# A change to a kernel

A Trainium2 kernel in raw Bass. Each change is traced through the code before it is run; then its result is given, and at the end why.

## The inputs

From the reference program:

~~~python
D_MODEL = 1024
BATCH = 1
SEQ = 256
DEPTH = 2
N_MIXERS = 2
N_POOL_LAYERS = (DEPTH + 1) // 2
N_ATTN_LAYERS = DEPTH // 2
ALPHA = (2.0 * DEPTH) ** 0.25
BETA = (8.0 * DEPTH) ** -0.25
LN_EPS = 1e-5
POOL_WINDOWS = (2, 4, 8, 16)
N_GROUPS = len(POOL_WINDOWS)
GROUP_W = D_MODEL // N_GROUPS
HEAD_DIM = 64
N_HEADS = D_MODEL // (2 * HEAD_DIM)
V_DIM = 2 * HEAD_DIM
D_ATTN = N_HEADS * V_DIM
Q_BLOCK = 128
NUM_BUCKETS = 32
MAX_EXACT = NUM_BUCKETS // 2
MAX_DISTANCE = 128
D_FF = ((int(math.ceil(8 * D_MODEL / 3)) + 255) // 256) * 256
DEPTH_2 = 1
N_HEADS_A = 8
N_HEADS_B = 8
D_A = N_HEADS_A * HEAD_DIM
D_B = N_HEADS_B * HEAD_DIM
N_IDX_HEADS = 8
IDX_DIM = 64
D_RNN = 512
N_RNN_BLOCKS = 8
RNN_BLOCK = D_RNN // N_RNN_BLOCKS
CONV_WIDTH = 4
LRU_C = 8.0
D_FF_2 = 4 * D_MODEL
MOBA_BLOCK = 256
MOBA_TOPK = 3
DSA_MAX_TOPK = 256
N_BUCKETS = 32
N_BRANCHES = 3
N_ATTN_HEADS = N_HEADS_A + N_HEADS_B
EPS = 1e-6
NEG = -1e30
D_IN = sum(IN_SPLITS)
_drawn_inputs = setup_inputs
def setup_inputs(seed=0):
    out = dict(first_inputs(seed))
    for name, value in second_inputs(seed + 1).items():
        if name != "x":
            out[name + "_2"] = value
    return out
def setup_inputs(seed=0):
    import zlib
    import numpy as np
    out = dict(_drawn_inputs(seed))
    spreads = {}
    factors = {'pool_scale': 4.373, 'subln_g': 5.042, 'b_r_2': 8.0, 'b_i_2': 6.576}
    for name, (base, spread) in spreads.items():
        noise = np.random.default_rng([zlib.crc32(name.encode()), seed]).standard_normal(out[name].shape)
        drawn = base * np.exp(spread * noise) if base else spread * noise
        out[name] = __import__('jax').numpy.asarray(drawn.astype(out[name].dtype))
    for name, factor in factors.items():
        out[name] = (out[name] * factor).astype(out[name].dtype)
    return out
~~~

## The kernel

This version passes the check below. Parts that the changes do not touch are left out, as marked.

~~~python
import math
from contextlib import ExitStack
import numpy as np
import concourse.bass as bass
from concourse import mybir
F32 = mybir.dt.float32
F32R = mybir.dt.float32r
ALU = mybir.AluOpType
ACT = mybir.ActivationFunctionType
P = 128
SEQ = 256
NT = SEQ // P
D = 1024
KT = D // P
# ... lines 15 to 19 left out
EPS = 1e-6
# ... lines 21 to 23 left out
HEADS = 8
# ... lines 25 to 30 left out
CT = D_RNN // P
# ... lines 32 to 65 left out
U_MLP = U_WO2 + 4
U_END = U_MLP + 2 * NCH2
# ... lines 68 to 71 left out
def lo_place(unit):
# ... lines 73 to 76 left out
    if U_MLP < unit < U_END - 1 and (unit - U_MLP) % 2:
# ... lines 78 to 81 left out
    if U_HEAD <= unit < U_HEAD + 8:
        return unit - U_HEAD
    if U_MOBA <= unit < U_MOBA + 4:
        return A_MOBA + unit - U_MOBA
    if U_DSA <= unit < U_DSA + 4:
        return A_DSA + unit - U_DSA
    return None
def mixer_turns():
    turns = []
    started, scored, applied = A_MOBA, A_MOBA, A_MOBA
    for unit in range(U_VA, U_GATE):
        apply = applied if applied < scored else None
        score = scored if scored < started else None
        applied += apply is not None
        scored += score is not None
        started += step_of(unit) is not None
        turns.append((unit, apply, score))
    assert applied == scored == started == A_END
    return turns
TURNS = mixer_turns()
# ... lines 102 to 107 stand in the diff
for _u in (*range(U_HEAD, U_HEAD + 8), *range(U_QI, U_KI + 1), *range(U_MOBA, U_GATE)):
    COPIED[_u] = len(COPIED)
CHUNKS = [(0, 0), (0, 1), (1, 0), (1, 1), (0, 2), (1, 2)]
ROWS = {}
_row = 0
for _name, _n in (("conv_b_2", 4), ("b_r_2", 4), ("b_i_2", 4), ("lru_lambda_2", 4), ("conv_w_2", 16),
                  ("subln_g", 1)):
    ROWS[_name] = (_row, _n)
    _row += _n
NROWS = _row
def buckets():
    rel = np.arange(384) - 127
    n = np.maximum(rel, 0)
    nf = np.maximum(n, 1).astype(np.float32)
    large = 16 + (np.log(nf / np.float32(16)) / np.float32(math.log(MAXD / 16)) * np.float32(16)).astype(np.int32)
    b = np.where(n < 16, n, np.minimum(large, NBUCK - 1))
    one = ((b[None] == np.arange(NBUCK)[:, None]) & (rel >= 0)[None]).astype(np.float32)
    mask = np.where(rel >= 0, 0.0, NEG).astype(np.float32)
    return np.concatenate([one, mask[None]])
def pool_matrices():
# ... lines 128 to 141 left out
def build(nc, t, out):
    with ExitStack() as ctx:
        def sb(name, shape, dt=F32):
            return ctx.enter_context(nc.sbuf_tensor(name, shape, dt))
        def sem(name):
            return ctx.enter_context(nc.semaphore(name))
# ... lines 148 to 151 left out
        x = sb("x_rows", [P, NT, D])
# ... lines 153 to 157 left out
        gb = sb("gb", [P, 3, D])
# ... lines 159 to 168 left out
        wi_s = sb("wi_s", [P, NT, IDX_HEADS])
        stats = sb("stats", [P, NT, 2, 6])
        mv = sb("mv", [P, NT, 2])
        vareps = sb("vareps", [P, 16])
        rstd = sb("rstd", [P, 16])
# ... lines 174 to 177 left out
        sumsq = sb("sumsq", [P, 2, HEADS])
# ... lines 179 to 200 left out
        nbuf = view(10240, NT, D)
        v1, o1 = view(0, NT, D), view(2048, NT, D)
# ... lines 203 to 205 left out
        v_a, v_b = view(0, NT, 512), view(1024, NT, 512)
# ... lines 207 to 213 left out
        head_scr, sq_scr = view(10240, NT, P), view(8192, NT, D)
        merged, sig, prod = view(0, KT, SEQ), view(2048, 4, SEQ), view(3072, 4, SEQ)
        banks8 = ctx.enter_context(nc.psum_tensor("bank", [P, 8, 512], F32))
        bank = [banks8[:, i, :] for i in range(8)]
# ... lines 218 to 235 left out
        x_in = [sem(f"x_in{i}") for i in range(NT)]
# ... lines 237 to 254 left out
        rows_done = sem("rows_done")
        v_link = sem("v_link")
        s_link = sem("s_link")
        var_ready = sem("var_ready")
        rstd_ready = sem("rstd_ready")
        ss_ready = sem("ss_ready")
# ... lines 261 to 286 left out
        applied = sem("applied")
        o_copied = sem("o_copied")
        o_squared = sem("o_squared")
        wi_turned = sem("wi_turned")
        dotted = sem("dotted")
        dots_relu = sem("dots_relu")
        dots_used = sem("dots_used")
        conv_ready = sem("conv_ready")
        ri_ready = sem("ri_ready")
        ri_act = sem("ri_act")
        ri_sig = sem("ri_sig")
        lru_act = sem("lru_act")
        lru_u2 = sem("lru_u2")
        lru_root = sem("lru_root")
        gelu_sq = sem("gelu_sq")
        gelu_z = sem("gelu_z")
        gelu_t = sem("gelu_t")
        yc_ready = sem("yc_ready")
        yc_rounded = sem("yc_rounded")
        y_ready = sem("y_ready")
        gate_act = sem("gate_act")
# ... lines 308 to 314 stand in the diff
            return slice(h * 512, (h + 1) * 512)
        def col(name, k=0):
            at = ROWS[name][0] + k
            return par[:, at:at + 1]
        SMALL = 16 * 4
        def cols(name, k):
            at = ROWS[name][0] + k
            return par[:, at:at + 4]
        def part(tile, slot, a):
            return tile[slot][:, :].rearrange("p (a b) -> p a b", a=a)
        def by_rows(w, k0, nk, c0, nc_):
            return w[k0 * P:(k0 + nk) * P, c0:c0 + nc_].rearrange("(k p) c -> p k c", p=P)
        def load(eng, unit, slot, parts, waits=True):
            if waits:
                eng.wait_ge(lo_done, unit - (SLOTS - 1))
            for dst, src in parts:
                eng.dma_start(dst, src).then_inc(raw_in[slot], 16)
        def halved(slot, src):
            a, b = src.shape[1:]
            dst = raw[slot][:, 0:a * b].rearrange("p (a b) -> p a b", a=a)
            return [(dst[:, h * a // 2:(h + 1) * a // 2, :], src[:, h * a // 2:(h + 1) * a // 2, :]) for h in (0, 1)]
# ... lines 336 to 341 left out
        def load_ffn(eng, f):
# ... lines 343 to 347 left out
            if u0 == 0:
                load_unit(eng, 2, by_rows(gate, 0, KT, CH, CH))
                load_unit(eng, 3, by_rows(up, 0, KT, CH, CH))
                load_unit(eng, 4, by_rows(down, 0, 2, 0, D))
# ... lines 352 to 360 left out
            load_unit(eng, u0 + 3 * NCH - 1, by_rows(down, DFF // P - 2, 2, 0, D))
        def load_mlp(eng):
# ... lines 363 to 374 left out
            load_unit(eng, U_END - 1, by_rows(down, DFF2 // P - 2, 2, 0, D))
        @block.sync
        def _(eng):
            eng.dma_start(pool_m, t["c_pool"]).then_inc(pool_m_in, 16)
            for i in range(NT):
# ... lines 380 to 383 left out
            def load_ln0():
                for r, name in enumerate(("ln_mix_g", "ln_mix_b")):
                    src = t[name].rearrange("a b -> (a b)")[0:D]
                    eng.dma_start(gb[:, r, :], src.partition_broadcast(P)).then_inc(ln0_in, 16)
# ... lines 388 to 390 left out
            for j in range(4):
                load_unit(eng, U_V + j, by_rows(w, 2 * j, 2, 2 * D, D))
            for h in range(HEADS):
                load_heads(eng, U_HEAD + h, w, h * VD, D + h * VD)
            for j in range(4):
                load_unit(eng, U_WO + j, by_rows(t["w_o"], 2 * j, 2, 0, D))
# ... lines 397 to 400 left out
            for j in range(2):
                load_unit(eng, U_QI + j, by_rows(w, 0, KT, O_QI + 256 * j, 256))
            load_unit(eng, U_KI, by_rows(w, 0, KT, O_KI, 72))
            for j in range(2):
                load_unit(eng, U_VB + j, by_rows(w, 4 * j, 4, O_VB, 512))
            for j in range(4):
                load_heads(eng, U_MOBA + j, w, O_QA + P * j, O_KA + P * j)
            for j in range(2):
                load_unit(eng, U_XC + j, by_rows(w, 0, KT, O_XC + 256 * j, 256))
            for j in range(4):
                load_heads(eng, U_DSA + j, w, O_QB + P * j, O_KB + P * j)
            for j in range(2):
                load_unit(eng, U_YC + j, by_rows(w, 0, KT, O_YC + 256 * j, 256))
            for c in range(6):
                of_half, b = CHUNKS[c]
                for j in range(2):
                    load_unit(eng, U_GATE + 3 * c + j, by_rows(w, 0, KT, O_GT + b * D + of_half * 512 + j * 256, 256))
                load_unit(eng, U_GATE + 3 * c + 2,
                          by_rows(t[("w_pa_2", "w_pb_2", "w_pc_2")[b]], 0, 4, of_half * 512, 512))
            for j in range(4):
                load_unit(eng, U_WO2 + j, by_rows(t["w_o_2"], 2 * j, 2, 0, D))
# ... lines 422 to 428 stand in the diff
        def mm(*a, **k):
            return nc.tensor.matmul(*a, skip_group_check=True, **k)
        def three(out_, w, w_rest, a, a_rest, start, stop):
            mm(out_, w, a, start=start, stop=False)
            mm(out_, w, a_rest, start=False, stop=False)
            return mm(out_, w_rest, a, start=False, stop=stop)
        def lo_part(slot, place, a):
            return lo_cells[slot][:, place:place + UW].rearrange("p (a b) -> p a b", a=a)
        def project(slot, outs, hi, lo, nk=KT, place=0):
            whi, wlo = part(w_hi, slot, nk), lo_part(slot, place, nk)
            for j, o in enumerate(outs):
                for k in range(nk):
                    c = slice(j * P, (j + 1) * P)
                    last = three(o, whi[:, k, c], wlo[:, k, c], hi[:, k, :], lo[:, k, :], k == 0, k == nk - 1)
            return last
        def apart(banks, w, cols, ks, first):
            for j, b in enumerate(banks):
                for k in ks:
                    last = mm(b[:, 0:cols], w[:, k, j * P:(j + 1) * P], x_both[:, k, 0:cols],
                              start=(first and k == 0), stop=(not first and k == KT - 1))
            return last
        def project_apart(slot, banks, place, narrow_first=False, between=None):
# ... lines 451 to 453 left out
            for n, (w, cols) in enumerate(turns):
                if n and between:
                    between()
                last = apart(banks, w, cols, range(KT), n == 0)
            return last
        def row_phase(eng, unit, rounds, begin):
            for j in range(begin, 2):
# ... lines 461 to 463 left out
                rows((unit + j) % SLOTS, acc, x_hi, x_lo, 2 * j, 2, D, False, False).then_inc(unit_done, 1)
# ... lines 465 to 467 left out
        def rows(slot, banks, hi, lo, k0, nk, width, first, final, tiles=range(NT), between=None, at=None):
            whi, wlo = (part(w, slot, nk) for w in (w_hi, w_lo))
            for i in tiles:
                for k in range(nk):
                    a, al = (v[:, k0 + k, i * P:(i + 1) * P] for v in (hi, lo))
                    start, stop = first and k == 0, final and k == nk - 1
                    cols = [slice(n * 512, (n + 1) * 512) for n in range(width // 512)]
# ... lines 475 to 478 left out
                    if between and k == (nk - 1 if at is None else at):
                        between()
# ... lines 481 to 489 left out
        def last_pair(eng, unit, first, second, ready=None, between=None):
            whi, wlo = (part(w, (unit + 1) % SLOTS, 2) for w in (w_hi, w_lo))
            hi, lo, k0 = second
            for i in range(NT):
                last = rows(unit % SLOTS, acc, *first, 2, D, False, False, (i,), None if i else between, 0)
# ... lines 495 to 500 left out
                for n in range(2):
                    c, tok = half(n), slice(i * P, (i + 1) * P)
                    for k in range(2):
                        last = three(acc[i][n], hi[:, k0 + k, tok], lo[:, k0 + k, tok], whi[:, k, c], wlo[:, k, c],
                                     False, k == 1)
                    if (i, n) != (NT - 1, 1):
                        last.then_inc(rows_done, 1)
            last.then_inc(unit_done, 1)
        def quarter_done(eng, phase, units, i, h):
            if (i, h) == (NT - 1, 1):
                eng.wait_ge(unit_done, units)
            else:
                eng.wait_ge(rows_done, 3 * phase + 2 * i + h + 1)
        acc = [[bank[0][:, :], bank[1][:, :]], [bank[2][:, :], bank[3][:, :]]]
# ... lines 515 to 530 left out
        def pe_pair(eng, p):
# ... lines 532 to 534 left out
            for h in range(2):
                for i in range(NT):
# ... lines 537 to 587 left out
        def pe_turn_hidden(eng, ready, count, b):
            eng.wait_ge(ready, count)
            for i in range(NT):
# ... lines 591 to 594 left out
        def pe_ffn(eng, f, ev, rounds, idle):
# ... lines 596 to 619 left out
            def down(i, unit, slot):
                eng.wait_ge(lo_done, unit + 1)
                eng.wait_ge(h_ready, i + (f * NCH + 1))
                rows(slot, acc, h_hi[0], h_lo[0], 0, 2, D, False, False).then_inc(unit_done, 1)
# ... lines 624 to 637 left out
        def pe_mlp(eng):
# ... lines 639 to 649 left out
            def down(i, unit, slot):
                eng.wait_ge(lo_done, unit + 1)
                eng.wait_ge(m_ready, i + 1)
                rows(slot, acc, h_hi[0], h_lo[0], 0, 2, D, False, False).then_inc(unit_done, 1)
            hi, lo = (part(w, U_MLP % SLOTS, KT) for w in (w_hi, w_lo))
            pe_norm(eng, 5, nbuf, ((0, 0), (0, 1)))
# ... lines 656 to 662 left out
            pe_norm(eng, 5, nbuf, ((1, 0), (1, 1)))
# ... lines 664 to 684 left out
            eng.wait_ge(lo_done, U_END - 1)
            eng.wait_ge(m_ready, NCH2 - 1)
            last_pair(eng, U_END - 2, (h_hi[0], h_lo[0], 0), (h_hi[1], h_lo[1], 0),
# ... lines 688 to 694 left out
        def pe_turn_probs(eng, a):
# ... lines 696 to 700 left out
            for m in range(1 if a < A_MOBA else 2):
                for b in range(3):
                    c = slice(b * P, (b + 1) * P)
                    last = nc.tensor.transpose(bank[6 + m][:, c], prob[:, m, c], ident[:, :])
            last.then_inc(turned, 1)
        def pe_score(eng, a, unit):
# ... lines 707 to 713 left out
            for m in range(2):
                s, r = bank[2 * (a % 2) + m], slice(m * DH, (m + 1) * DH)
# ... lines 716 to 718 left out
        def pe_apply(eng, a):
# ... lines 720 to 725 left out
            if a < A_MOBA:
                h = slice(a * VD, (a + 1) * VD)
# ... lines 728 to 730 left out
            else:
                v = v_a if a < A_DSA else v_b
                for m in range(2):
                    hd = 2 * ((a - A_MOBA) % 4) + m
                    o, h = bank[5][m * DH:(m + 1) * DH, :], slice(hd * DH, (hd + 1) * DH)
# ... lines 736 to 738 left out
        def pe_dots(eng, g):
            if g >= 1:
                eng.wait_ge(dots_relu, 2 * g)
            for m in range(2):
                r, s = slice(m * DH, (m + 1) * DH), bank[2 + m]
# ... lines 744 to 746 left out
        def pe_first_values(eng):
# ... lines 748 to 758 left out
            pe_norm(eng, MIX_NORM, nbuf, ((0, 0), (0, 1)))
# ... lines 760 to 766 left out
            pe_norm(eng, MIX_NORM, nbuf, ((1, 0), (1, 1)))
# ... lines 768 to 776 left out
        def pe_mixer(eng):
            score_unit = {step_of(u): u for u in range(U_QI, U_GATE)}
            for unit, apply, score_step in TURNS[2:]:
# ... lines 780 to 792 left out
                elif U_VB <= unit < U_MOBA:
# ... lines 794 to 796 left out
                    for i in range(NT):
# ... lines 798 to 801 left out
                        if (i, j) == (0, 0):
                            eng.wait_ge(proj_copied, COPIED[U_KI] + 1)
                            for n in range(NT):
# ... lines 805 to 814 left out
        def pe_gates(eng):
# ... lines 816 to 818 left out
            for c in range(CT):
                for e in range(2):
                    r = slice(e * DH, (e + 1) * DH)
# ... lines 822 to 846 left out
        def _(eng):
# ... lines 848 to 855 left out
            for h in range(2):
                mm(bank[h][:, :], warm, scale_rows[:, half(h)], start=True, stop=True)\
                    .then_inc(scale_spread, 1)
            eng.wait_ge(pool_m_in, 16)
            for i, (src, dst) in enumerate(((slice(0, P + REACH), 0), (slice(P + REACH, 2 * P + REACH), P))):
# ... lines 861 to 876 left out
            for i in range(NT):
                for g in range(NG):
# ... lines 879 to 884 left out
                    for k in range(2):
                        last = mm(acc[i][g // 2][:, (g % 2) * 256:(g % 2) * 256 + 256],
# ... lines 887 to 896 left out
            for i in range(NT):
                eng.wait_ge(x_rounded, 4 * V_NORM + 2 * i + 1)
                tile_parts(acc[i], whi, far_hi, 0, range(2), i, True)
                tile_parts(acc[i], wlo, far_hi, 0, range(2), i)
# ... lines 901 to 903 left out
                last = tile_parts(acc[i], whi, far_lo, 0, range(2), i)
            last.then_inc(unit_done, 1)
            for j in range(1, 4):
# ... lines 907 to 909 left out
                rows((U_V + j) % SLOTS, acc, far_hi, far_lo, 2 * j, 2, D, False, j == 3).then_inc(unit_done, 1)
            def open_tile(i):
                eng.wait_ge(logits_read, HEADS - 1 + i)
                for h in range(2):
                    last = mm(acc[i][h], o_hi[:, 0, 0:P], arena_h[:, 0:512], start=True, stop=True)
# ... lines 915 to 933 left out
            def wo_rows(j, i, between=None):
                return rows((U_WO + j) % SLOTS, acc, o_hi, o_lo, 2 * j, 2, D, False, False, (i,), between, 0)
# ... lines 936 to 962 left out
        def round_unit(eng, unit, slot, landed, fresh=False, indexer=False):
# ... lines 964 to 966 left out
            if indexer:
                for o, i in split_views(slot, indexer)[0]:
                    last = nc.scalar.activation(o, i, ACT.Copy)
                last.then_inc(hi_done, 2)
                return
            for h in range(2):
                c = slice(h * UW // 2, (h + 1) * UW // 2)
                nc.scalar.activation(w_hi[slot][:, c], raw[slot][:, c], ACT.Copy).then_inc(hi_done, 1)
        def rest_unit(eng, unit, slot, indexer=False, place=0):
# ... lines 976 to 980 left out
            for h in range(0 if indexer else 2):
                eng.wait_ge(hi_done, unit * 2 + (h + 1))
                c = slice(h * UW // 2, (h + 1) * UW // 2)
# ... lines 984 to 986 left out
        def s_split(eng, unit):
            if unit < U_END:
                round_unit(eng, unit, unit % SLOTS, 32 * (unit // SLOTS + 1), unit < SLOTS, unit == U_KI)
        def v_split(eng, unit):
            if unit < U_END:
                rest_unit(eng, unit, unit % SLOTS, unit == U_KI, lo_place(unit))
        def s_pair(eng, p):
            eng.wait_ge(n_turned, 4 * O_NORM + p + 1)
            nc.scalar.activation(o_hi[:, 2 * p:2 * p + 2, :], bank[7][:, :].rearrange("p (h t) -> p h t", h=2),
                                 ACT.Identity, scale=sub_gain[:, 0:1]).then_inc(x_rounded, 1)
        def s_seed_tile(eng, i, factor):
            for h in range(2):
                nc.scalar.activation(acc[i][h], x[:, i, half(h)], ACT.Copy, scale=factor).then_inc(seeded, 1)
        def s_round(eng, ev, i, h):
            count, b = quarter(ev, i, h)
            eng.wait_ge(n_turned, count)
            nc.scalar.activation(normed(ev)[0][:, 4 * h:4 * h + 4, i * P:(i + 1) * P],
                                 b[:, :].rearrange("p (k t) -> p k t", k=4), ACT.Copy).then_inc(x_rounded, 1)
        def s_rounds(eng, ev, tiles=range(NT)):
# ... lines 1006 to 1008 left out
        def s_seed(eng, n, factor):
            for i in range(NT):
                for h in range(2):
# ... lines 1012 to 1014 left out
                    nc.scalar.activation(acc[i][h], x[:, i, half(h)], ACT.Copy, scale=factor).then_inc(seeded, 1)
        def s_first_round(eng, n, b, rounded):
            eng.wait_ge(h_turned, n)
            nc.scalar.activation(h_hi[0], b[:, :].rearrange("p (a b) -> p a b", a=2), ACT.Copy).then_inc(rounded, 1)
        hidden_rows = ffn_h.rearrange("p (a b) -> p a b", a=2)
        def s_ffn(eng, f):
            u0 = U_FFN[f]
            def tanh_of(i):
                eng.wait_ge(gate_read, i + (f * NCH + 1))
                nc.scalar.activation(ffn_e.rearrange("p (a b) -> p a b", a=2), gate_sum, ACT.Tanh,
                                     scale=0.5).then_inc(tanh_done, 1)
            def first_tanh():
                eng.wait_ge(unit_done, u0 + 1)
                nc.scalar.activation(ffn_e, bank[0][:, :], ACT.Tanh, scale=0.5).then_inc(tanh_done, 1)
            def round_h(i, before, buf=0):
# ... lines 1030 to 1032 left out
                nc.scalar.activation(h_hi[buf], hidden_rows, ACT.Copy).then_inc(h_rounded, 1)
# ... lines 1034 to 1052 left out
        def s_mlp(eng):
            def round_h(i, before, buf=0):
# ... lines 1055 to 1057 left out
                nc.scalar.activation(h_hi[buf], hidden_rows, ACT.Copy).then_inc(m_rounded, 1)
# ... lines 1059 to 1080 left out
        def s_softmax(eng, a):
# ... lines 1082 to 1084 left out
            for m in range(2):
                for i, c in enumerate((slice(0, P), slice(P, 384))):
                    last = nc.scalar.activation(prob_e[:, m, c], logit[:, m, c], ACT.Exp, scale=-1.0,
                                                bias=nmax[:, m, i:i + 1], accum_out=zsum[:, m, i:i + 1])
            last.then_inc(exp_ready, 1)
        def s_out_step(eng, a):
            if a < A_MOBA:
# ... lines 1092 to 1094 left out
                for i in range(NT):
                    last = nc.scalar.activation(head_scr[:, i, :], o1[:, i, a * VD:(a + 1) * VD], ACT.Square,
                                                accum_out=sumsq[:, i, a:a + 1])
            else:
                eng.wait_ge(applied, a + 1)
                b, pr = (a - A_MOBA) // 4, (a - A_MOBA) % 4
                last = nc.scalar.activation(y_hi[:, b, pr, :], bank[5][:, 0:SEQ], ACT.Copy)
            last.then_inc(o_squared, 1)
        def s_copy_unit(eng, unit):
            eng.wait_ge(unit_done, unit + 1)
            both = bank[5 if unit in BANK5 else 4][:, :].rearrange("p (a b) -> p a b", a=2)
            if unit == U_KI:
                nc.scalar.activation(wi_t, bank[4][DH:KI_COLS, 0:SEQ], ACT.Copy)
                nc.scalar.activation(ki[0:DH, :], bank[4][0:DH, 0:SEQ], ACT.Copy)
                nc.scalar.activation(ki[DH:P, :], bank[4][0:DH, 0:SEQ], ACT.Copy).then_inc(proj_copied, 1)
# ... lines 1110 to 1118 left out
            nc.scalar.activation(dst, both, ACT.Copy).then_inc(proj_copied, 1)
        def s_dots(eng, g):
            if g == 0:
                eng.wait_ge(wi_turned, 1)
                nc.scalar.activation(wi_s[:, :, :],
                                     bank[5][:, 0:NT * IDX_HEADS].rearrange("p (a b) -> p a b", a=NT), ACT.Copy)
# ... lines 1125 to 1129 left out
        def s_mixer(eng):
            for unit, apply, score_step in TURNS:
                if apply is not None:
# ... lines 1133 to 1135 left out
                    for m in range(2):
                        last = nc.scalar.activation(prob_t[:, m, :], bank[6 + m][:, 0:384], ACT.Copy)
# ... lines 1138 to 1145 left out
                if unit in (U_VA + 1, U_VB + 1):
                    eng.wait_ge(unit_done, unit + 1)
                    v = v_a if unit < U_VB else v_b
                    for i in range(NT):
                        last = nc.scalar.activation(v[:, i, :], bank[i][:, :], ACT.Copy)
# ... lines 1151 to 1155 left out
        def s_merged(eng, h):
            eng.wait_ge(merged_ready, h + 1)
            nc.scalar.activation(x_hi[:, 4 * h:4 * h + 4, :], merged[:, 4 * h:4 * h + 4, :],
                                 ACT.Identity, scale=0.5).then_inc(merged_rounded, 1)
        def s_gates(eng):
            for c in range(6):
                for j in range(3):
                    s_split(eng, U_GATE + 3 * c + j + 2)
                    if (c, j) == (0, 0):
                        eng.wait_ge(ri_ready, 1)
                        for m, o, f, k in ((0, gr, ACT.Exp, -1.0), (1, gi, ACT.Tanh, 0.5)):
                            for n in range(CT):
                                for e in range(2):
                                    r, q = (slice(at * DH, (at + 1) * DH) for at in (e, m ^ e))
                                    src = bank[2 * e + n // 2][q, (n % 2) * 256:(n % 2) * 256 + 256]
                                    last = nc.scalar.activation(o[r, n, :], src, f, scale=k,
# ... lines 1172 to 1174 left out
                        for i in range(NT):
                            for h in range(2):
                                nc.scalar.activation(acc[i][h], x[:, i, half(h)], ACT.Copy).then_inc(seeded, 1)
                        eng.wait_ge(proj_copied, len(COPIED))
                        nc.scalar.activation(gl, yc, ACT.Square).then_inc(gelu_sq, 1)
                    if (c, j) == (1, 2):
                        eng.wait_ge(ri_sig, CT)
                        for n in range(CT):
                            nc.scalar.activation(rt[:, n, :], gr[:, n, :], ACT.Tanh, scale=lru_c[:, n:n + 1])
                            nc.scalar.activation(ra[:, n, :], gr[:, n, :], ACT.Exp, scale=lru_c[:, n:n + 1])
                            last = nc.scalar.activation(rq[:, n, :], gr[:, n, :], ACT.Exp,
                                                        scale=lru_c[:, CT + n:CT + n + 1])
                        last.then_inc(lru_act, 1)
                        eng.wait_ge(gelu_z, 1)
                        nc.scalar.activation(gl, gl, ACT.Tanh, scale=GELU_B).then_inc(gelu_t, 1)
                    if (c, j) == (2, 2):
                        eng.wait_ge(lru_u2, 1)
                        nc.scalar.activation(rt, rt, ACT.Sqrt, scale=-0.25).then_inc(lru_root, 1)
                    if (c, j) == (4, 0):
                        eng.wait_ge(yc_ready, 1)
                        nc.scalar.activation(y_hi[:, 2], yc, ACT.Copy).then_inc(yc_rounded, 1)
# ... lines 1196 to 1198 left out
                    if j < 2:
# ... lines 1200 to 1202 left out
                        nc.scalar.activation(sig[:, 2 * j:2 * j + 2, :],
                                             bank[4 + j][:, :].rearrange("p (a b) -> p a b", a=2),
                                             ACT.Tanh, scale=0.5).then_inc(gate_act, 1)
            s_merged(eng, 1)
        def s_rms(eng, n, tiles=range(NT)):
            for i in tiles:
                for h in range(2):
                    if n == 0:
                        eng.wait_ge(z_ready, 2 * i + h + 1)
                        src = x[:, i, half(h)]
                    else:
                        quarter_done(eng, 2 + n, U_MLP if n == 1 else U_END, i, h)
                        src = acc[i][h]
                    nc.scalar.activation(sq_scr[:, i, half(h)], src, ACT.Square,
                                         accum_out=sumsq[:, i, h:h + 1]).then_inc(ss_ready, 1)
        @block.scalar
        def _(eng):
# ... lines 1220 to 1227 left out
            nc.scalar.activation(nmax[:, 0, 0:1], minus_half[:, :], ACT.Copy)
            eng.wait_ge(x_in[0], 16)
            for h in range(2):
                eng.wait_ge(scale_copied, h + 1)
                nc.scalar.activation(acc[0][h], x[:, 0, half(h)], ACT.Copy, scale=ALPHA).then_inc(seeded, 1)
            for g in range(NG):
                eng.wait_ge(pooled, g + 1)
                nc.scalar.activation(pool_d[:, 2 * g:2 * g + 2, :], bank[4 + g][:, :].rearrange("p (a b) -> p a b", a=2),
                                     ACT.Copy).then_inc(pool_copied, 1)
# ... lines 1237 to 1240 left out
            nc.scalar.activation(par[:, :], bank[4][:, 0:NROWS], ACT.Copy).then_inc(small_read, 1)
            nc.scalar.activation(vec, bank[4][0:24, 64:448], ACT.Copy, scale=1.0 / SM).then_inc(small_read, 1)
# ... lines 1243 to 1254 left out
            nc.scalar.activation(sp[:, 2, :], sp[:, 1, :], ACT.Exp, scale=-1.0).then_inc(s_link, 1)
# ... lines 1256 to 1261 left out
            for i in range(NT):
                for h in range(2):
                    last = nc.scalar.activation(v1[:, i, h * 512:(h + 1) * 512], acc[i][h], ACT.Copy)
# ... lines 1265 to 1291 left out
            def scaled(i):
                eng.wait_ge(rstd_ready, 12 + 2 * i)
                for h in range(2):
                    eng.wait_ge(zg_ready, 2 * i + h + 1)
                    nc.scalar.activation(nbuf[:, i, half(h)], nbuf[:, i, half(h)], ACT.Identity,
                                         scale=rstd[:, i:i + 1]).then_inc(n_ready, 1)
            s_rms(eng, 0, (0,))
            scaled(0)
            s_rounds(eng, 4, (0,))
            s_split(eng, U_VA + 1)
            s_rms(eng, 0, (1,))
            scaled(1)
            s_rounds(eng, 4, (1,))
            s_mixer(eng)
            s_gates(eng)
            for j in range(3):
                s_split(eng, U_WO2 + j + 2)
            s_rms(eng, 1, (0,))
            s_split(eng, U_MLP + 1)
            s_rms(eng, 1, (1,))
            eng.wait_ge(unit_done, U_MLP)
# ... lines 1313 to 1318 stand in the diff
            def __call__(self, ins):
                self.n += 1
                ins.then_inc(self.s, 1)
                self.eng.wait_ge(self.s, self.n)
        V = nc.vector
        TILE_COLS = (slice(0, P), slice(P, 384))
        TABLE_COLS = (slice(P, SEQ), slice(0, SEQ))
        BACKWARDS = (slice(P - 1, None, -1), slice(SEQ - 1, None, -1))
        var_count = [0]
        def variance(out_cols, src, factor, eps):
            V.tensor_scalar(vareps[:, out_cols], src, factor, eps, ALU.mult, ALU.add).then_inc(var_ready, 1)
            var_count[0] += 1
            return var_count[0]
        def v_low(eng, ev, i, h):
            count, b = quarter(ev, i, h)
            eng.wait_ge(x_rounded, count)
            k, q = slice(4 * h, 4 * h + 4), slice(i * P, (i + 1) * P)
            src = b[:, :].rearrange("p (k t) -> p k t", k=4)
            hi, lo = normed(ev)
            V.tensor_tensor(lo[:, k, q], src, hi[:, k, q].bitcast(F32), ALU.subtract).then_inc(x_ready, 1)
        def v_pair_low(eng, p):
            eng.wait_ge(x_rounded, 4 * O_NORM + p + 1)
            h = slice(2 * p, 2 * p + 2)
            V.scalar_tensor_tensor(o_lo[:, h, :], bank[7][:, :].rearrange("p (h t) -> p h t", h=2), sub_gain[:, 0:1],
                                   o_hi[:, h, :].bitcast(F32), ALU.mult, ALU.subtract).then_inc(x_ready, 1)
        def v_statistics(eng, link, i, done):
            for h in range(2):
                done(i, h)
                ins = V.bn_stats(stats[:, i, h, :], acc[i][h])
            link(ins)
            link(V.bn_aggr(mv[:, i, :], stats[:, i, :, :]))
            return variance(slice(i, i + 1), mv[:, i, 1:2], 1.0, LN_EPS)
        def v_rows(eng, link, i, n, ready, between=None):
            for h in range(2):
                last = V.scalar_tensor_tensor(x[:, i, half(h)], acc[i][h], mv[:, i, 0:1], gb[:, 0, half(h)],
                                              ALU.subtract, ALU.mult)
            link(last)
            if between:
                between()
            eng.wait_ge(rstd_ready, n)
            for h in range(2):
                V.scalar_tensor_tensor(x[:, i, half(h)], x[:, i, half(h)], rstd[:, i:i + 1], gb[:, 1, half(h)],
                                       ALU.mult, ALU.add).then_inc(ready, 1)
        def v_layernorm(eng, link, ev, done, vectors, loaded, unit):
            n = v_statistics(eng, link, 0, done)
            eng.wait_ge(vectors, loaded)
            v_rows(eng, link, 0, n, n_ready)
            n = v_statistics(eng, link, 1, done)
            v_low(eng, ev, 0, 0)
            if ev == V_NORM:
                v_rows(eng, link, 1, n, n_ready)
                v_low(eng, ev, 1, 0)
                v_split(eng, unit)
                v_low(eng, ev, 0, 1)
                v_low(eng, ev, 1, 1)
                return
            v_low(eng, ev, 0, 1)
            v_rows(eng, link, 1, n, n_ready)
            v_low(eng, ev, 1, 0)
            v_low(eng, ev, 1, 1)
            if ev == 0:
                v_split(eng, 0)
            v_split(eng, unit)
        def v_merged_low(eng, h):
            eng.wait_ge(merged_rounded, h + 1)
            k = slice(4 * h, 4 * h + 4)
# ... lines 1385 to 1393 stand in the diff
                src = acc[i][h] if in_psum else x[:, i, half(h)]
                V.scalar_tensor_tensor(nbuf[:, i, half(h)], src, rstd[:, i:i + 1], gb[:, row, half(h)],
                                       ALU.mult, ALU.mult).then_inc(n_ready, 1)
        def both_halves(o, b):
            return V.tensor_reduce(o, banks8[:, b:b + 2, :].rearrange("p a (h t) -> p a t h", h=2),
                                   mybir.AxisListType.X, ALU.add)
        def v_ffn(eng, f):
            u0 = U_FFN[f]
            def gate_total(i, gate_unit):
                eng.wait_ge(unit_done, gate_unit + 1)
                both_halves(gate_sum, 4).then_inc(gate_read, 1)
            def silu(i):
                eng.wait_ge(tanh_done, i + (f * NCH + 1))
                V.scalar_tensor_tensor(ffn_t, ffn_e, 1.0, gate_sum.rearrange("p a b -> p (a b)"), ALU.add,
                                       ALU.mult).then_inc(silu_done, 1)
            def hidden(i, up_unit, direct=None):
                eng.wait_ge(unit_done, up_unit + 1)
                total = direct
                if direct is None:
                    both_halves(up_sum, 6).then_inc(up_read, 1)
# ... lines 1414 to 1416 left out
                ins = V.scalar_tensor_tensor(ffn_h, ffn_t, 0.5, total, ALU.mult, ALU.mult)
# ... lines 1418 to 1427 left out
            V.scalar_tensor_tensor(ffn_t, ffn_e, 1.0, bank[0][:, :], ALU.add, ALU.mult).then_inc(gate_read, 1)
# ... lines 1429 to 1432 left out
            V.scalar_tensor_tensor(ffn_h, ffn_t, 0.5, bank[6][:, :], ALU.mult, ALU.mult).then_inc(product_done, 1)
# ... lines 1434 to 1456 left out
        def v_mlp(eng):
            def square(i, unit, fresh=False, final=False, b=4):
# ... lines 1459 to 1468 left out
                V.scalar_tensor_tensor(ffn_h, total, 0.0, other, ALU.max, ALU.mult).then_inc(sq_done, 1)
# ... lines 1470 to 1475 left out
            V.scalar_tensor_tensor(ffn_h, bank[4][:, :], 0.0, ffn_e, ALU.max, ALU.mult).then_inc(sq_done, 1)
# ... lines 1477 to 1500 left out
        def v_logits(eng, link, a):
# ... lines 1502 to 1504 left out
            if a >= A_DSA:
                for m in range(2):
                    last = V.tensor_tensor(logit[:, m, :], bank[2 * (a % 2) + m][:, 0:384], chosen, ALU.add)
                link(last)
            for m in range(2):
                slot = a if a < A_MOBA else 8 + 2 * (a - A_MOBA) + m if a < A_DSA else 2 * (a - A_DSA) + m
                for i in range(NT):
                    c = TILE_COLS[i]
                    src = logit[:, m, c] if a >= A_DSA else bank[2 * (a % 2) + m][:, c]
                    last = V.tensor_tensor_reduce(logit[:, m, c], src, table[:, slot, BACKWARDS[i]], -SM, 3e38,
                                                  ALU.add, ALU.min, nmax[:, m, i:i + 1])
            last.then_inc(logits_read, 1)
        def v_probs(eng, link, a):
# ... lines 1518 to 1521 left out
            if a < A_MOBA:
                link(V.tensor_scalar(rz[:, 1, :], rz[:, 1, :], neg_lam[:, 0:1], None, ALU.mult))
            for m in range(1 if a < A_MOBA else 2):
                for i, c in enumerate(TILE_COLS):
                    last = V.tensor_scalar(prob[:, m, c], prob_e[:, m, c], rz[:, m, i:i + 1], None, ALU.mult)
            if a < A_MOBA:
                link(last)
                for i, c in enumerate(TILE_COLS):
                    last = V.scalar_tensor_tensor(prob[:, 0, c], prob_e[:, 1, c], rz[:, 1, i:i + 1], prob[:, 0, c],
                                                  ALU.mult, ALU.add)
# ... lines 1532 to 1542 left out
        def v_dots(eng, link, g):
            for m in range(2):
                eng.wait_ge(dots_relu, 2 * g + m + 1)
                for i, c in enumerate(TILE_COLS):
                    w = wi_s[:, i, 2 * g + m:2 * g + m + 1]
                    if g == 0 and m == 0:
                        last = V.tensor_scalar(score[:, c], dots[:, m, c], w, None, ALU.mult)
                    else:
                        last = V.scalar_tensor_tensor(score[:, c], dots[:, m, c], w, score[:, c], ALU.mult, ALU.add)
                last.then_inc(dots_used, 1)
                eng.wait_ge(dots_used, 2 * g + m + 1)
            if g == 3:
                eng.wait_ge(causal_in, 16)
                for i, c in enumerate(TILE_COLS):
                    last = V.scalar_tensor_tensor(work[:, c], score[:, c], IDX_SCALE, causal[:, TABLE_COLS[i]],
                                                  ALU.mult, ALU.add)
# ... lines 1559 to 1566 left out
        def v_conv(eng, link, n):
# ... lines 1568 to 1570 left out
            link(V.tensor_scalar(o, xc[:, n, 3:259], col("conv_w_2", 12 + n), col("conv_b_2", n), ALU.mult, ALU.add))
            for tap in (2, 1, 0):
                ins = V.scalar_tensor_tensor(o, xc[:, n, tap:tap + 256], col("conv_w_2", 4 * tap + n), o,
                                             ALU.mult, ALU.add)
# ... lines 1575 to 1577 left out
        def v_mixer(eng, link):
            for unit, apply, score_step in TURNS:
# ... lines 1580 to 1591 left out
                if unit == U_MOBA - 2 + TOPK // 8:
                    link(V.tensor_scalar(chosen, work, -2e38, NEG, ALU.is_gt, ALU.mult))
# ... lines 1594 to 1597 left out
        def v_gates(eng, link):
            for c in range(6):
                half, b = CHUNKS[c]
                for j in range(3):
                    v_split(eng, U_GATE + 3 * c + j + 2)
                    if 3 * c + j < CT:
                        g = gr[:, 3 * c + j, :]
                        eng.wait_ge(ri_act, 1)
                        link(V.tensor_scalar(g, g, 1.0, None, ALU.add))
                        V.reciprocal(g, g).then_inc(ri_sig, 1)
                    if (c, j) == (1, 1):
                        eng.wait_ge(gelu_sq, 1)
                        link(V.tensor_scalar(gl, gl, GELU_A, 1.0, ALU.mult, ALU.add))
                        V.tensor_tensor(gl, gl, yc, ALU.mult).then_inc(gelu_z, 1)
                    if (c, j) == (1, 2):
                        eng.wait_ge(ri_act, 2)
                        link(V.scalar_tensor_tensor(gi, gi, 1.0, conv, ALU.add, ALU.mult))
                    if (c, j) == (2, 0):
                        eng.wait_ge(lru_act, 1)
                        link(V.scalar_tensor_tensor(rt, rq, 1.0, rt, ALU.add, ALU.mult))
                        V.tensor_scalar(rt, rt, -4.0 * ROOT_MIN, None, ALU.min).then_inc(lru_u2, 1)
                    if (c, j) == (2, 1):
                        eng.wait_ge(gelu_t, 1)
                        link(V.scalar_tensor_tensor(yc, gl, 1.0, yc, ALU.add, ALU.mult))
                    if (c, j) == (3, 0):
                        eng.wait_ge(lru_root, 1)
                        link(V.tensor_tensor(rt, rt, gi, ALU.mult))
                        for n in range(CT):
                            last = V.tensor_tensor_scan(gr[:, n, :], ra[:, n, :], rt[:, n, :], 0.0, ALU.mult, ALU.add)
                        link(last)
                    if (c, j) == (3, 1):
                        V.scalar_tensor_tensor(yc, yc, 0.5, gr, ALU.mult, ALU.mult).then_inc(yc_ready, 1)
# ... lines 1630 to 1634 left out
                    if j == 2:
                        eng.wait_ge(unit_done, U_GATE + 3 * c + 3)
                        m = merged[:, 4 * half:4 * half + 4, :]
                        o = m if b == 0 else prod
                        eng.wait_ge(gate_act, 2 * c + 2)
                        for n in range(2):
                            last = V.scalar_tensor_tensor(
                                o[:, 2 * n:2 * n + 2, :], sig[:, 2 * n:2 * n + 2, :], 1.0,
                                bank[6 + n][:, :].rearrange("p (a b) -> p a b", a=2), ALU.add, ALU.mult)
                        last.then_inc(p_read, 1)
                        eng.wait_ge(p_read, c + 1)
                        if b:
                            ins = V.tensor_tensor(m, m, prod, ALU.add)
# ... lines 1648 to 1652 left out
        def _(eng):
# ... lines 1654 to 1657 left out
            for h in range(2):
                eng.wait_ge(scale_spread, h + 1)
                V.tensor_copy(gb[:, 2, half(h)], bank[h][:, :]).then_inc(scale_copied, 1)
            eng.wait_ge(scale_copied, 2)
            for h in range(2):
                eng.wait_ge(pool_w_in[h], 16)
                w = pool_w[:, 2 * h:2 * h + 2]
                scale = gb[:, 2, half(h)].rearrange("p (g d) -> p g d", g=2).unsqueeze(2).broadcast_to([P, 2, 2, 256])
                V.tensor_tensor(w, w, scale, ALU.mult).then_inc(pool_scaled, 1)
# ... lines 1667 to 1670 left out
            link(V.tensor_scalar(sp[:, 0, :], lam, -1.0, None, ALU.mult))
            V.tensor_tensor(sp[:, 1, :], sp[:, 0, :], lam, ALU.max).then_inc(v_start, 1)
            b0 = ROWS["b_r_2"][0]
            for m, k in ((0, -1.0), (1, 0.5)):
                V.tensor_scalar(gate_b[:, 4 * m:4 * m + 4], par[:, b0 + 4 * m:b0 + 4 * m + 4], k, None, ALU.mult)
            V.tensor_scalar(sub_gain[:, :], col("subln_g"), 1.0 - LAMBDA_INIT, None, ALU.mult).then_inc(v_start, 1)
            v_layernorm(eng, link, V_NORM, lambda i, h: quarter_done(eng, 0, U_V, i, h), gb_in, 16 * 3, U_V + 1)
# ... lines 1678 to 1681 left out
            link(V.scalar_tensor_tensor(sp[:, 0, :], sp[:, 0, :], 0.0, sp[:, 3, :], ALU.max, ALU.add))
            for k in range(2):
                V.tensor_scalar(lru_c[:, k * CT:(k + 1) * CT], sp[:, 0, :], -LRU_C * (k + 1), None, ALU.mult)
# ... lines 1685 to 1692 left out
            by_head = [v[:, 0:2 * HEADS].rearrange("p (i h) -> p i h", i=NT) for v in (vareps, rstd)]
            def v_pair_variance(p):
                eng.wait_ge(o_squared, 2 * p + 2)
                g = slice(2 * p, 2 * p + 2)
                V.tensor_scalar(by_head[0][:, :, g], sumsq[:, :, g], 1.0 / VD, LN_EPS,
                                ALU.mult, ALU.add).then_inc(var_ready, 1)
                var_count[0] += 1
                return var_count[0]
            def v_pair_rows(p, n):
                eng.wait_ge(rstd_ready, n)
                eng.wait_ge(o_copied, 2 * p + 2)
                o = o1[:, :, 2 * p * VD:(2 * p + 2) * VD].rearrange("p i (h v) -> p i h v", h=2)
                r = by_head[1][:, :, 2 * p:2 * p + 2].unsqueeze(3).broadcast_to([P, NT, 2, VD])
                V.tensor_tensor(o, o, r, ALU.mult).then_inc(n_ready, 1)
# ... lines 1707 to 1738 left out
            v_layernorm(eng, link, 3, lambda i, h: quarter_done(eng, 1, U_FFN[1], i, h), gb_in, 16 * 5,
                        U_FFN[1] + 1)
            v_ffn(eng, 1)
            ffn_done = lambda i, h: quarter_done(eng, 2, U_VA, i, h)
            def with_gain(i, h):
                V.tensor_tensor(nbuf[:, i, half(h)], x[:, i, half(h)], gb[:, 2, half(h)], ALU.mult)\
# ... lines 1745 to 1752 left out
            rms_variance(eng, link, 0, 0)
# ... lines 1754 to 1756 left out
                v_low(eng, 4, 0, 1)
            v_rows(eng, link, 1, n, z_ready, tile0_low)
            for h in range(2):
                eng.wait_ge(z_ready, 3 + h)
                with_gain(1, h)
            rms_variance(eng, link, 0, 1)
            v_low(eng, 4, 1, 0)
            v_low(eng, 4, 1, 1)
            v_split(eng, U_VA + 1)
            v_mixer(eng, link)
            v_gates(eng, link)
            v_merged_low(eng, 1)
            for j in range(3):
                v_split(eng, U_WO2 + j + 2)
            eng.wait_ge(gb_in, 16 * 9)
            v_rms_rows(eng, 0, rms_variance(eng, link, 1, 0), 1, True)
            n_rms = rms_variance(eng, link, 1, 1)
            v_low(eng, 5, 0, 0)
            v_rms_rows(eng, 1, n_rms, 1, True)
            v_low(eng, 5, 0, 1)
            v_low(eng, 5, 1, 0)
            v_low(eng, 5, 1, 1)
# ... lines 1779 to 1788 stand in the diff
            def load_gb(*names_layers):
                for name, k, r in names_layers:
                    src = t[name].rearrange("a b -> (a b)")[k * D:(k + 1) * D]
                    eng.dma_start(gb[:, r, :], src.partition_broadcast(P)).then_inc(gb_in, 16)
            done = [0, 0]
            def ln_root():
                at = slice(done[1], done[1] + 1)
                eng.wait_ge(var_ready, done[0] + 1)
                G.tensor_tensor(rstd[:, at], vareps[:, at], minus_half[:, :], ALU.pow).then_inc(rstd_ready, 1)
                done[0] += 1
            def ln_roots():
                for i in range(NT):
                    done[1] = i
                    ln_root()
            G.memset(warm, 1.0).then_inc(set_done, 1)
            G.memset(scale_rows, 0.0).then_inc(rows_clear, 1)
            G.memset(ones, 1.0).then_inc(set_done, 1)
            G.memset(opener.bitcast(F32), 1.0).then_inc(set_done, 1)
            G.memset(minus_half[:, :], -0.5).then_inc(set_done, 1)
            eng.wait_ge(set_done, 4)
# ... lines 1809 to 1813 left out
            G.tensor_tensor(lprod, lp[:, 0:4:2], lp[:, 1:4:2], ALU.mult).then_inc(lam_prod, 1)
# ... lines 1815 to 1830 left out
            for m, name in enumerate(("w_r_2", "w_i_2")):
                for e in range(2):
                    r = slice(e * DH, (e + 1) * DH)
                    to = slice((m ^ e) * DH, (m ^ e) * DH + DH)
# ... lines 1835 to 1838 left out
            for p in range(4):
                v, r = (a[:, 0:2 * HEADS].rearrange("p (i h) -> p i h", i=NT)[:, :, 2 * p:2 * p + 2]
                        for a in (vareps, rstd))
                eng.wait_ge(var_ready, done[0] + 1)
                G.tensor_tensor(r, v, minus_half[:, 0:1].unsqueeze(2).broadcast_to([P, NT, 2]), ALU.pow)\
                    .then_inc(rstd_ready, 1)
# ... lines 1845 to 1853 left out
            for i in range(NT):
# ... lines 1855 to 1863 left out
def kernel(**inputs):
# ... lines 1865 to 1884 left out
    out = nc.dram_tensor("out", (SEQ, D), F32, kind="ExternalOutput").ap()
    build(nc, rows_of, out)
    r = run_bass_kernel_spmd(nc, [arrays], core_ids=[0])
    return r.results[0]["out"].reshape(1, SEQ, D)
~~~

## The check

Each version is built for the chip and then run in the instruction-level simulator with its race detector on. The run must end, and the outputs must be finite and agree with the reference within bounds. A version can fail by a data race, a semaphore race, a deadlock, NaN or inf, wrong values, a read of memory that it has not written, or a refusal by the build. The simulator fills memory that was never written with NaN and refuses most reads of bytes that still belong to an earlier tile.

## Change 1, to the kernel above

~~~diff
--- before.py
+++ after.py
@@ -102,6 +102,7 @@
 HEAD_TURNS = [(U_HEAD + i if i < 8 else None, i - 2 if i >= 2 else None, i - 1 if 1 <= i <= 8 else None)
               for i in range(10)]
 V_NORM, O_NORM, MIX_NORM = 1, 2, 4
+ROOTS = 18
 SHIFT = 48
 KI_COLS = DH + IDX_HEADS
 COPIED = {}
@@ -308,7 +309,9 @@
         p_read = sem("p_read")
         merged_ready = sem("merged_ready")
         merged_rounded = sem("merged_rounded")
+        gained = sem("gained")
         out_ready = sem("out_ready")
+        last_ready = sem("last_ready")
         stored = sem("stored")
         block = ctx.enter_context(nc.Block())
         def half(h):
@@ -422,7 +425,10 @@
             load_mlp(eng)
             for i in range(NT):
                 for h in range(2):
-                    eng.wait_ge(out_ready, 2 * i + h + 1)
+                    if (i, h) == (NT - 1, 1):
+                        eng.wait_ge(last_ready, 1)
+                    else:
+                        eng.wait_ge(out_ready, 2 * i + h + 1)
                     eng.dma_start(out[i * P:(i + 1) * P, half(h)], x[:, i, half(h)]).then_inc(stored, 16)
             eng.wait_ge(stored, 2 * 16 * NT)
             eng.wait_ge(vec_out, 16)
@@ -1313,6 +1319,11 @@
             s_rounds(eng, 5)
             s_mlp(eng)
             s_rms(eng, 2)
+            eng.wait_ge(gained, 2 * NT)
+            eng.wait_ge(rstd_ready, ROOTS)
+            i = NT - 1
+            nc.scalar.activation(x[:, i, half(1)], nbuf[:, i, half(1)], ACT.Copy, scale=rstd[:, i:i + 1])\
+                .then_inc(last_ready, 1)
         class Link:
             def __init__(self, eng, s):
                 self.eng, self.s, self.n = eng, s, 0
@@ -1385,9 +1396,13 @@
             V.scalar_tensor_tensor(x_lo[:, k, :], merged[:, k, :], 0.5, x_hi[:, k, :].bitcast(F32),
                                    ALU.mult, ALU.subtract).then_inc(x_ready, 2)
         def rms_variance(eng, link, n_rms, i):
+            eng.wait_ge(ss_ready, 4 * n_rms + 2 * i + 1)
+            link(V.tensor_scalar(sumsq[:, i, 2:3], sumsq[:, i, 0:1], D * EPS, None, ALU.add))
             eng.wait_ge(ss_ready, 4 * n_rms + 2 * i + 2)
-            link(V.tensor_tensor(sumsq[:, i, 2:3], sumsq[:, i, 0:1], sumsq[:, i, 1:2], ALU.add))
-            return variance(slice(i, i + 1), sumsq[:, i, 2:3], 1.0 / D, EPS)
+            V.tensor_scalar(vareps[:, i:i + 1], sumsq[:, i, 1:2], sumsq[:, i, 2:3], 1.0 / D,
+                            ALU.add, ALU.mult).then_inc(var_ready, 1)
+            var_count[0] += 1
+            return var_count[0]
         def v_rms_rows(eng, i, n, row, in_psum):
             eng.wait_ge(rstd_ready, n)
             for h in range(2):
@@ -1779,10 +1794,16 @@
             v_split(eng, U_MLP + 1)
             v_mlp(eng)
             for i in range(NT):
-                eng.wait_ge(rstd_ready, rms_variance(eng, link, 2, i))
                 for h in range(2):
-                    V.scalar_tensor_tensor(x[:, i, half(h)], acc[i][h], rstd[:, i:i + 1], gb[:, 0, half(h)],
-                                           ALU.mult, ALU.mult).then_inc(out_ready, 1)
+                    quarter_done(eng, 4, U_END, i, h)
+                    V.tensor_tensor(nbuf[:, i, half(h)], acc[i][h], gb[:, 0, half(h)], ALU.mult).then_inc(gained, 1)
+                n = rms_variance(eng, link, 2, i)
+                eng.wait_ge(gained, 2 * i + 2)
+                eng.wait_ge(rstd_ready, n)
+                for h in range(NT - i):
+                    V.tensor_scalar(x[:, i, half(h)], nbuf[:, i, half(h)], rstd[:, i:i + 1], None, ALU.mult)\
+                        .then_inc(out_ready, 1)
+            assert n == ROOTS
         @block.gpsimd
         def _(eng):
             G = nc.gpsimd
~~~

### Trace

1. The hunks in order.
- H1: adds the constant `ROOTS = 18`.
- H2: adds semaphores `gained` and `last_ready`.
- H3 (sync): the store of quarter (1,1) of `x` waits `last_ready >= 1` in place of `out_ready >= 4`.
- H4 (scalar): after `s_rms(eng, 2)`, waits `gained >= 4` and `rstd_ready >= 18`, then a Copy from `nbuf[:, 1, half(1)]` to `x[:, 1, half(1)]` with scale `rstd[:, 1:2]`, incrementing `last_ready`.
- H5 (vector): `rms_variance` becomes two `tensor_scalar` ops on `sumsq[:, i, 0:3]` and `vareps[:, i]`, behind two `ss_ready` waits.
- H6 (vector): the final loop adds a `tensor_tensor` from `acc[i][h]` (PSUM banks 0 to 3) and `gb[:, 0]` into `nbuf`, behind `quarter_done(eng, 4, U_END, i, h)`, incrementing `gained`; then `rms_variance`, two waits, and `NT - i` scalings into `x`; `assert n == ROOTS`.

2. Is `ROOTS` 18? The passing line `eng.wait_ge(rstd_ready, 12 + 2 * i)` in `scaled(i)` puts the roots of `rms_variance(.., 0, 0)` and `(.., 0, 1)` at 12 and 14, with the tile-1 layernorm root at 13 between them. After these come `rms_variance(eng, link, 1, 0)` = 15, `(1, 1)` = 16, and the final two, 17 and 18. The full count agrees: three earlier layernorms give 6, four pair variances give 10, the last layernorm's tile 0 gives 11. The assertion holds and H4 waits for the last root.

3. H5 arithmetic. The first op writes s0 + D·EPS into `sumsq[:, i, 2:3]`; the second writes (s1 + s0 + D·EPS)/D = (s0 + s1)/D + EPS, the old value up to rounding. The column 2 is read as a pointer scalar by the next Vector op, and `link(...)` stands between them. `sumsq[:, i, 0:1]` is covered by `ss_ready >= 4n + 2i + 1` and `1:2` by `+ 2`, matching the increment per (i, h) in `s_rms`. One pointer scalar and one immediate, all SBUF float32 from partition 0: legal. `var_ready` still rises once per call.

4. H3 counts. `range(NT - i)` gives h = 0, 1 for i = 0 and h = 0 for i = 1, so `out_ready` reaches 3. The sync queue waits 1, 2, 3, then `last_ready >= 1`. Each has a single incrementing engine. No wait remains at 4.

5. Can anything wait in a cycle? Vector's `quarter_done(eng, 4, ...)` waits `rows_done >= 13, 14, 15` and `unit_done >= U_END`; `s_rms(eng, 2)` calls `quarter_done(eng, 2 + n, U_END, ...)` with n = 2, the same values. Scalar's new waits come after all four `ss_ready` increments, and the Vector path to `gained = 4` and root 18 needs only those and GpSimd's roots. No cycle.

6. The new PSUM reads. Before the change, the line `eng.wait_ge(rstd_ready, rms_variance(eng, link, 2, i))` stood before Vector's read of `acc[i][h]`. It contained `ss_ready >= 8 + 2i + 2`, so both Scalar `Square` reads of `acc[i][0]` and `acc[i][1]` had finished. That wait now comes after the reads. Run by hand:
- (0,0): TensorE raises `rows_done` to 13. Scalar passes `quarter_done` and runs `activation(sq_scr[:, 0, half(0)], acc[0][0], ACT.Square, ...)`, which reads bank 0, 128 partitions, 512 columns. Vector passes the same wait and runs `V.tensor_tensor(nbuf[:, 0, half(0)], acc[0][0], ...)`, which reads bank 0, the same partitions.
- (0,1): both wait `rows_done >= 14` and read bank 1. Vector's first `ss_ready` wait (9) is only inside the `rms_variance` call that follows.
- (1,0): Vector has seen `ss_ready >= 10`, which covers banks 0 and 1 only. Both read bank 2 behind `rows_done >= 15`.
- (1,1): both read bank 3 behind `unit_done >= U_END`.

7. Does any printed line order these pairs? Vector to Scalar: the only Scalar wait on `gained` is after `s_rms(eng, 2)`, so it orders no `Square`. Scalar to Vector: the waits at 9, 10, 11, 12 each follow the read of the bank they would cover. Bank 0's `Square` comes after `s_mlp`, whose semaphores `v_mlp` may consume, and it increments only `ss_ready`, so nothing in the omitted body of `v_mlp` can follow it short of an `ss_ready` wait. All four pairs are unordered.

8. Are two reads a fault? The Trainium skill's page "PSUM — Partial Sum Buffer" states that any two different engines on one bank and quadrant at once raise `PSUM_COLLISION`, a ScalarE read against a VectorE read included, and that colliding readers mostly get wrong data. Its rule is to guard by bank and quadrant. Here the two engines are released by the same increment on the same bank and all four quadrants. The passing code orders such readers where they are printed: `v_low` waits `x_rounded` before it reads the bank `s_round` read, and `v_rms_rows` reads `acc` behind `rstd_ready`. H6 drops that order, which is a PSUM bank conflict.

9. The new writes of `nbuf`. Its last readers before them are `pe_norm(eng, 5, nbuf, ...)` on TensorE at the start of `pe_mlp`. The same page states that matmuls start and complete in program order, and a transpose is a matmul, so `rows_done >= 13` from `last_pair` covers them. `nbuf = view(10240, NT, D)` begins at 10240 and `sq_scr = view(8192, NT, D)` spans 2048 elements, 8192 to 10239; they are disjoint. The bodies of `view` and the places of the MLP scratch buffers are left out, so overlap with those cannot be decided.

10. The reads of `nbuf`. Vector reads tile 0 behind `gained >= 2` and tile 1 behind `gained >= 4`; Scalar reads `nbuf[:, 1, half(1)]` behind `gained >= 4`. Every byte read is written by H6 first. `rstd[:, 1:2]` is read by both behind `rstd_ready >= 18`, in SBUF, reads only.

11. The writes of `x`. Vector writes (0,0), (0,1), (1,0) and Scalar writes (1,1), disjoint columns. Values: acc·gain·rstd, the old product in another order. `gb[:, 0]` is now read without the `rstd_ready` wait before it; the printed `eng.wait_ge(gb_in, 16 * 9)` precedes it on Vector, and the list of loads is left out. The Copy with a pointer scale: the Trainium skill's page "ScalarE activation tables: per-element evaluation and per-set limits" says Copy gets its own operand handling in the compiler back end without saying what it refuses. Printed Copies use immediate scales and pointer scales use Identity, so a refusal at build is possible and unproven.

12. Weighing. Counts, arithmetic and SBUF orderings close. The unordered Scalar and Vector reads of banks 0 to 3 hold on every schedule and follow from printed lines; a build refusal of the pointer-scaled Copy would come earlier and rests on nothing printed. The forecast is a data race, a bank conflict first met on bank 0 between the final `Square` and the new `tensor_tensor`.

Verdict before the run: it fails with a data race (chance of passing: 17 in 100).

### Result

The version failed with a data race.

~~~text
PsumBankConflict: PSUM bank conflict (core 0): Activation READ(bank) and the earlier DVE READ(bank) both use PSUM bank 0, partitions 0-31, and nothing orders them: the earlier instruction is DVE instruction #941 and engine Activation is only synchronized with DVE instructions through #940.
Prior Instruction I-7413 : DVE TensorTensor wait:S[rows_done]>=13 out=[dt.float32@arena_set+10240:[[13728, 128], [1, 512]]] in=[dt.float32@bank_set:[[4096, 128], [1, 512]], dt.float32@gb_set:[[3072, 128], [1, 512]]] op=AluOpType.mult  update:S[gained]++1
Current Instruction I-5983 : ACT Activation wait:S[rows_done]>=13 out=[dt.float32@arena_set+8192:[[13728, 128], [1, 512]], dt.float32@sumsq_set:[[16, 128], [1, 1]]] in=[dt.float32@bank_set:[[4096, 128], [1, 512]], 0, 1, 0] func=ActivationFunctionType.Square  update:S[ss_ready]++1
~~~

## Trying a fix

Steps 6 to 8 found this: DVE #941 is the `gained` multiply, I-5983 the `Square`, both released by `rows_done>=13` on bank 0. Vector must follow the matching `ss_ready` increment in all four quarters; it still multiplies before the root arrives.

~~~diff
--- before.py
+++ after.py
@@ -1796,5 +1796,5 @@
             for i in range(NT):
                 for h in range(2):
-                    quarter_done(eng, 4, U_END, i, h)
+                    eng.wait_ge(ss_ready, 8 + 2 * i + h + 1)
                     V.tensor_tensor(nbuf[:, i, half(h)], acc[i][h], gb[:, 0, half(h)], ALU.mult).then_inc(gained, 1)
                 n = rms_variance(eng, link, 2, i)
~~~

Vector now reads quarters behind `ss_ready` 9, 10, 11 and 12, each raised by the `Square` on that bank, itself behind `quarter_done`; TensorE's writes stay ordered through Scalar. Scalar waits on `gained` only after its fourth `Square`, so no cycle forms. No count changes. Remaining risks are the pointer-scaled Copy, which got past the build, and `nbuf` overlapping left-out scratch; neither appeared in the message. Passing is likely. Chance of passing: 90 in 100.

The patched version passed the check.

The run confirms that the patched version is free of the reported conflict in the simulator; it was not run on a chip. The patch cures the fault. "Vector must follow" is too strong: a `Square` that waits on `gained` would also be ordered. Given up are the two engines' concurrent reads of a bank and, in the last norm, H5's early add, which now starts after both `Square` reads of its tile.

## Why change 1 failed

The rule that decides the case is that of the Trainium skill's page "PSUM — Partial Sum Buffer": two engines must not use one bank and quadrant at once, reads included. Before the change, the `ss_ready` wait for `8 + 2 * i + 2` inside `rms_variance`, which was called ahead of the `acc` reads, supplied the order. By that page a chip would be harmed when the reads overlap: `PSUM_COLLISION`, status 1004, mostly wrong data (not run).

The trace in hindsight. The forecast was right, and steps 6 to 8 decided it. One remark of step 11 is too wide: printed pointer scales are not all on Identity, since `ACT.Tanh` and `ACT.Exp` in `s_gates` take `scale=lru_c[:, n:n + 1]`.

The doubt of step 11 is settled: the failing version built and ran, so the Copy with a pointer scale was not refused, and the patched version keeps it and passes. `assert n == ROOTS` held, which confirms the 18 of step 2; its count of 6, 10, 11 rested on left-out lines. The message's offsets 10240 and 8192 match step 9, whose ordering rested on the left-out body of `pe_norm`. The overlap left open there raised nothing in the patched version's simulator run.

To carry over. When a change moves a PSUM access ahead of a wait, check whether that wait also ordered it against another engine's access, read or write, to the same bank and quadrant. Two engines that wait on the same producer count are ordered against the producer, not against each other.
